# A change to a kernel

A Trainium2 kernel in raw Bass. Each change is traced through the code before it is run; then its result is given, and at the end why.

## The inputs

From the reference program:

~~~python
D_MODEL = 1024
BATCH = 1
SEQ = 256
DEPTH = 2
N_A_LAYERS = DEPTH // 2
N_B_LAYERS = DEPTH - N_A_LAYERS
D_FF = 2816
A_HEADS = 8
A_KEY_DIM = 128
A_VAL_DIM = D_MODEL // A_HEADS
A_FORGET_DIM = A_HEADS * A_KEY_DIM
A_VAL_WIDTH = A_HEADS * A_VAL_DIM
A_IN_WIDTH = 2 * A_FORGET_DIM + 2 * A_VAL_WIDTH
A_CHUNK = 64
B_WINDOWS = (128, 512, 2048)
B_DILATIONS = (1, 4, 16)
B_GROUPS = 3
B_HEADS = 16
B_HEAD_DIM = D_MODEL // B_HEADS
B_QKV_WIDTH = B_GROUPS * B_HEADS * B_HEAD_DIM
B_BLOCK = 128
NUM_BUCKETS = 32
MAX_DISTANCE = 2048
EPS = 1e-6
N_A_LAYERS_2 = DEPTH // 2
N_B_LAYERS_2 = DEPTH - N_A_LAYERS_2
HEAD_DIM = 64
SB_HEADS = D_MODEL // HEAD_DIM
SWA_Q_HEADS = D_MODEL // HEAD_DIM
SWA_KV_HEADS = 4
SWA_GROUP = SWA_Q_HEADS // SWA_KV_HEADS
WINDOW = 128
Q_BLOCK = 128
ROPE_THETA = 10000.0
RMS_EPS = 1e-6
FFN_RES_SCALE = 0.5
_drawn_inputs = setup_inputs
def setup_inputs(seed=0):
    out = dict(first_inputs(seed))
    for name, value in second_inputs(seed + 1).items():
        if name != "x":
            out[name + "_2"] = value
    return out
def setup_inputs(seed=0):
    import zlib
    import numpy as np
    out = dict(_drawn_inputs(seed))
    spreads = {}
    factors = {'k_gain': 3.381,
     'b_q_gain': 3.607,
     'ffn1_norm_2': 6.31,
     'mix_norm_2': 4.928,
     'ffn2_norm_2': 7.312,
     'kv_norm_2': 8.0,
     'swa_sinks_2': 166.074,
     'final_norm_2': 23.987}
    for name, (base, spread) in spreads.items():
        noise = np.random.default_rng([zlib.crc32(name.encode()), seed]).standard_normal(out[name].shape)
        drawn = base * np.exp(spread * noise) if base else spread * noise
        out[name] = __import__('jax').numpy.asarray(drawn.astype(out[name].dtype))
    for name, factor in factors.items():
        out[name] = (out[name] * factor).astype(out[name].dtype)
    return out
~~~

## The kernel

This version passes the check below. Parts that the changes do not touch are left out, as marked.

~~~python
import math
from contextlib import ExitStack
import numpy as np
import concourse.bass as bass
from concourse import mybir
ALU = mybir.AluOpType
ACT = mybir.ActivationFunctionType
AX = mybir.AxisListType
F32 = mybir.dt.float32
F32R = mybir.dt.float32r
I32 = mybir.dt.int32
P = 128
T = 256
D = 1024
KC = D // P
# ... lines 16 to 22 left out
GATE_MIN = 2.0 ** -60
GATE_MAX_IN = 60.0 * math.log(2.0)
NEG = -1e30
HEADS = 16
HD = 64
GROUPS = 3
# ... lines 29 to 34 left out
A_HEADS = 8
# ... lines 36 to 103 left out
def build_program(nc, io, upto=None):
# ... lines 105 to 176 left out
    ROW = 3 * P
# ... lines 178 to 180 left out
    bias_rows = sb("bias_rows", [P, GROUPS, ROW], F32, spare)
# ... lines 182 to 200 left out
    lb = sb("lb", [P, A_HEADS])
    oml = sb("oml", [P, A_HEADS])
    ln_oml = sb("ln_oml", [P, A_HEADS])
    lbt = sb("lbt", [P, 4, A_HEADS])
# ... lines 205 to 244 left out
    ps = ctx.enter_context(nc.psum_tensor("ps", [P, 8, 2 * T], F32))
# ... lines 246 to 268 left out
    lb_exp = sem("lb_exp")
    lb_ready = sem("lb_ready")
    eps_ready = sem("eps_ready")
    bias_in, bias_masked, bias_made, bias_copied, bias_stored = [sem(n) for n in ("bias_in", "bias_masked", "bias_made", "bias_copied", "bias_stored")]
# ... lines 273 to 331 left out
    before = dict(zip(order[1:], order))
# ... lines 333 to 372 left out
    HG_BIAS_BANK = 6
    HG_BIAS_AT = (8, 10, 12)
# ... lines 375 to 429 left out
    DL_UNIT = 3 * GROUPS
    DL_UNITS = HEADS // 4
    DL_SLOTS = DL_UNIT * DL_UNITS
# ... lines 433 to 441 left out
    def dl_projected(point):
        if point == 2 * DL_SLOTS - 1:
            return DL_SLOTS - 1
        if point == 3:
            return 0
        return point // 2 - 1 if point % 2 == 0 and 2 <= point // 2 < DL_SLOTS else None
# ... lines 448 to 514 left out
    sw_oT = [sb(f"sw_oT{n}", [P, KC, T], F32R, region) for n in range(2)]
# ... lines 516 to 520 left out
    SW_UNITS = HEADS // 4
    SW_TICKS = SW_UNITS + NPAIR
# ... lines 523 to 534 left out
    def sw_at(t, offset):
        return [u for u in range(SW_UNITS) if u + offset == t]
    block = ctx.enter_context(nc.Block())
    @block.sync
    def _(sp):
# ... lines 540 to 587 left out
        for layer in layers:
# ... lines 589 to 604 left out
            if layer == "swa":
                twos("swa", (io["swa_w_q_2"][0], 0))
                rows_of("swa_out", io["swa_w_o_2"][0])
# ... lines 608 to 612 left out
    def _(pe):
# ... lines 614 to 700 left out
        def out_slot(name, m, oT, o_base, mid):
# ... lines 702 to 730 left out
        def hgrn():
            st, e = stages["hgrn"], reads["hgrn"]
            def early(t):
                if t == 3:
                    pe.wait_ge(aux_ready, 1)
            def late(t):
# ... lines 737 to 783 left out
            for t in range(HG_TICKS):
# ... lines 785 to 787 left out
                elif t < HG_SLOTS:
                    products(n, n // 2, n % 2, "k8", xg_hi, xg_lo, st["fill"] + t, t % 2,
                             wait_x=(xg_ready, g_before[e]) if t == 0 else None, mid=lambda: early(t))
                else:
                    if t == HG_SLOTS:
                        pe.wait_ge(hg_oln, sum(start + 5 < HG_SLOTS for start in HG_START))
                        pe.wait_ge(bias_copied, GROUPS)
                    out_slot("hgrn_out", t - HG_SLOTS, hg_oT, 0, lambda: late(t))
# ... lines 796 to 803 left out
                late(t)
                if t in HG_BIAS_AT:
                    g = HG_BIAS_AT.index(t)
                    if g:
                        pe.wait_ge(bias_copied, g)
                    else:
                        pe.wait_ge(bias_masked, 2)
                    nc.tensor.matmul(ps[:, HG_BIAS_BANK, 0:ROW], rbx8[:, P * g:P * (g + 1)], onehot[:, ROW * g:ROW * (g + 1)],
                                     start=True, stop=True).then_inc(bias_made, 1)
        def dil():
            st, e, ek = stages["dil"], reads["dil"], reads["dil"] - 1
            def steps(point):
# ... lines 816 to 873 left out
            for t in range(DL_TICKS):
                if t < DL_SLOTS:
# ... lines 876 to 878 left out
                    if values:
                        value_products(n, n // 2, n % 2, "k8", hi, lo, st["fill"] + t, t % 2, mid=lambda: steps(2 * t))
                    else:
                        products(n, n // 2, n % 2, "k8", hi, lo, st["fill"] + t, t % 2,
                                 wait_x=(xg_ready, g_before[e]) if t == 0 else None, mid=lambda: steps(2 * t))
                    if t == 0:
                        sum_squares(e)
                else:
                    if t == DL_SLOTS:
                        pe.wait_ge(dl_ln, 2 * GROUPS * DL_UNITS)
                    out_slot("dil_out", t - DL_SLOTS, dl_oT, 8, lambda: steps(2 * t))
                steps(2 * t + 1)
        def stick():
            st, e = stages["stick"], reads["stick"]
            def early(t):
                for u in sk_sums_at(t):
                    for part, done, last in ((sk_hi, sk_hid, False), (sk_lo, sk_lod, True)):
                        for odd in range(2):
                            pe.wait_ge(done, 2 * u + odd + 1)
                            nc.tensor.matmul(sk_second(sk_all, odd), sk_suffix[:, :], sk_second(part, odd),
                                             start=False, stop=last, skip_group_check=True)
                            nc.tensor.matmul(sk_first(sk_all, odd), sk_suffix[:, :], sk_first(part, odd),
                                             start=False, stop=False, skip_group_check=True)
                            mm = nc.tensor.matmul(sk_first(sk_all, odd)[:, :, P:T], sk_ones[:, :], sk_second(part, odd),
                                                  start=False, stop=last, skip_group_check=True)
                    mm.then_inc(sk_sum, 1)
            def late(t):
# ... lines 906 to 936 left out
            for t in range(SK_TICKS):
                n = st["base"] + t
                if SK_QK <= t < SK_SLOTS:
                    value_products(n, n // 2, n % 2, "k8", xg_hi, xg_lo, st["fill"] + t, t % 2, mid=lambda: early(t))
                elif t < SK_SLOTS:
                    products(n, n // 2, n % 2, "k8", xg_hi, xg_lo, st["fill"] + t, t % 2,
                             wait_x=(xg_ready, g_before[e]) if t == 0 else None, mid=lambda: early(t))
                else:
                    if t == SK_SLOTS:
                        pe.wait_ge(sk_wr, SK_UNITS)
                    out_slot("stick_out", t - SK_SLOTS, sk_oT, 16, lambda: early(t))
                if t == 0:
                    sum_squares(e)
                late(t)
# ... lines 951 to 965 left out
        def swa():
            st, e = stages["swa"], reads["swa"]
            def early(t):
                for u in sw_at(t, 1):
                    pe.wait_ge(evac_done, st["fill"] + u + 3)
                    if u:
                        pe.wait_ge(sw_sin, u)
                    if u > 2:
                        pe.wait_ge(o_ready, 24 + 2 * (u - 2))
                    nc.tensor.matmul(ps[:, SW_OUT, :], const("rot"), sw_t[:, u % 2, :], start=True, stop=True).then_inc(sw_rot, 1)
                for u in sw_at(t, 3):
                    pe.wait_ge(sw_sc0, u + 1)
                    pe.wait_ge(sw_sc1, u + 1)
                    if u + 1 < SW_UNITS:
                        pe.wait_ge(sw_masked, 8 * (u + 2))
                    for a in range(4):
                        for tile in range(2):
                            nc.tensor.transpose(sw_keys0(sw_turn, a)[:, P * tile:P * (tile + 1)], sw_biased(u, a, tile)[:, 0:P], ident)
                        tr = nc.tensor.transpose(sw_keys1(sw_turn, a), sw_biased(u, a, 1)[:, P:T], ident)
                    tr.then_inc(sw_turned, 1)
            def late(t):
                for u in sw_at(t, 3):
# ... lines 988 to 990 left out
                    pe.wait_ge(sw_sin, min(u + 3, SW_UNITS))
# ... lines 992 to 1018 left out
            for t in range(SW_TICKS):
                if t < SW_UNITS:
                    n = st["base"] + t
                    products(n, n // 2, n % 2, "k8", xg_hi, xg_lo, st["fill"] + t, t % 2,
# ... lines 1023 to 1031 stand in the diff
        pe.wait_ge(x_arrived, 16)
        for m in range(NPAIR):
            for c in range(2):
                for t in range(T // P):
                    tr = nc.tensor.transpose(ps[:, X_BANKS[m], T * c + P * t:T * c + P * (t + 1)],
# ... lines 1037 to 1072 left out
    def _(act):
# ... lines 1074 to 1078 left out
        def split_high(n, n2, par, kind, halves=(0, 1)):
# ... lines 1080 to 1082 left out
            for half in halves:
# ... lines 1084 to 1086 left out
                nc.scalar.activation(whi[:, par, off:off + size], raw[:, 2 * par + half, :size], ACT.Copy).then_inc(hi_done, 1)
        def high_x(e, m, fill):
            act.wait_ge(evac_done, fill + 3)
            for which, col in updates[e][1]:
                for c in range(2 * m, 2 * m + 2):
                    nc.scalar.activation(operand[which][0][:, c, :], x[:, c, :], ACT.Copy,
# ... lines 1093 to 1097 left out
            for c in range(2 * m, 2 * m + 2) if e == LAST else ():
                col = GAIN["final_norm_2"] + c
                nc.scalar.activation(fin[:, c, :], x[:, c, :], ACT.Copy, scale=gains[:, col:col + 1]).then_inc(final_y, 1)
# ... lines 1101 to 1108 left out
        def ffn(f):
            st = stages[f"up{f}"]
            def body(i):
# ... lines 1112 to 1116 left out
                nc.scalar.activation(pair(gate[:, :]), wide(UP_BANKS[0], 0), ACT.Copy).then_inc(gate_copied, 1)
# ... lines 1118 to 1129 left out
                nc.scalar.activation(pair(h[:, :]), wide(UP_BANKS[1], 0), ACT.Copy).then_inc(h_copied, 1)
                split_high(*ahead_of(st, i, 1), (1,))
                act.wait_ge(h_made, p + 1)
                nc.scalar.activation(hidden(i, 0), pair(h[:, :]), ACT.Copy).then_inc(hhi_done, 1)
# ... lines 1134 to 1142 left out
        def out_slot(name, m):
            st = stages[name]
            for pair_of in range(NPAIR) if m == NPAIR - 1 else ():
                high_x(update_of[name], pair_of, st["fill"] + pair_of)
            split_high(*ahead_of(st, m // 2, m % 2))
        def hgrn():
# ... lines 1149 to 1168 left out
            def late(t):
                for hd in hg_heads(t, 5):
                    act.wait_ge(hg_oss, hd + 1)
                    if hd:
                        act.wait_ge(hg_on, hd)
                    nc.scalar.activation(hg_rms[:, :], hg_sums(hd), ACT.Ln, scale=1.0 / P, bias=eps[:, :]).then_inc(hg_oln, 1)
                    act.wait_ge(hg_oln, hd + 1)
                    nc.scalar.activation(hg_rms[:, :], hg_rms[:, :], ACT.Exp, scale=-0.5).then_inc(hg_or, 1)
                for u in hg_split(t):
                    act.wait_ge(hg_og, u + 1)
                    nc.scalar.activation(hg_oT[0][:, 2 * u:2 * u + 2, :], hg_out[:, 2 * u:2 * u + 2, :], ACT.Copy).then_inc(hg_ohi, 1)
                for hd in hg_heads(t, 4):
                    act.wait_ge(hg_o, hd + 1)
                    if hd:
                        act.wait_ge(hg_oss, hd)
                    nc.scalar.activation(hg_osq[:, :], ps[:, HG_OUT, 0:T], ACT.Square).then_inc(hg_os2, 1)
                    nc.scalar.activation(hg_out[:, hd, :], ps[:, HG_OUT, 0:T], ACT.Copy).then_inc(hg_oc, 1)
            def store_bias(g, quarter):
                rows = REPEAT // 2
                act.dma_start(bass.AP(bias_dram.tensor, HEADS * P * ROW * g + rows * ROW * quarter, [[4 * rows * ROW, P], [ROW, rows], [1, ROW]]),
                              bias_rows[:, g:g + 1, :].broadcast_to([P, rows, ROW])).then_inc(bias_stored, 16)
            at_mask = CONST_AT["hg_mask"][0]
            act.dma_start(hg_mask[:, :, :].rearrange("p l t -> p (l t)"), io["consts"][:, at_mask:at_mask + (LEVELS - 1) * P]).then_inc(hg_mask_in, 16)
            for t in range(HG_TICKS):
                if t == 1:
                    act.wait_ge(lb_steps, 2)
                    nc.scalar.activation(lbt[:, 0:2, :], lbt[:, 0:2, :], ACT.Exp).then_inc(lb_exp, 1)
                for nth in range(BIAS_STORES):
                    if t == min(HG_BIAS + 2 + nth, HG_TICKS - 4 + nth // 3):
                        if nth % 4 == 0:
                            act.wait_ge(bias_copied, nth // 4 + 1)
                        store_bias(nth // 4, nth % 4)
                if t < HG_SLOTS:
                    u, j = hg_slot(t)
                    n = st["base"] + t
                    if t % 3 == 2 and t - 1 < HG_PAIRED:
                        decays(t - 1)
                    if t == 0:
                        split_high(*ahead_of(st, 0, 0), (0,))
# ... lines 1208 to 1213 stand in the diff
                    if j == 0:
                        sigmoid_exp(3 * u + 1, hg_exp[:, :], hg_exp[:, :], -1.0)
                        sigmoid_end(3 * u + 1, hg_exp[:, :])
                    if j == 1:
# ... lines 1218 to 1221 left out
                        if u == 0:
                            act.wait_ge(lb_ready, 7)
                            nc.scalar.activation(ln_oml[:, :], lbt[:, 3, :], ACT.Ln).then_inc(hg_ln, 1)
# ... lines 1225 to 1235 left out
                        for a in range(2):
                            hd, cols = 2 * u + a, slice(T * a, T * (a + 1))
                            lf = nc.scalar.activation(c[:, cols], c[:, cols], ACT.Ln, scale=oml[:, hd:hd + 1], bias=lb[:, hd:hd + 1])
# ... lines 1239 to 1241 left out
                    if j == 2:
# ... lines 1243 to 1247 left out
                        for tt in range(T // P):
                            op = nc.scalar.activation(hg_v[:, u % 2, tt, :], bank_of(st["fill"] + t)[:, W2 * tt:W2 * (tt + 1)], ACT.Copy,
                                                      scale=r_col[:, tt:tt + 1])
                        op.then_inc(evac_done, 1)
                    if j == 3:
                        sigmoid_exp(HG_QFI + u + 1, hg_gate(u), hg_gate(u), -1.0)
# ... lines 1254 to 1263 stand in the diff
        def dil():
            st = stages["dil"]
            def load_bias(hd):
                src = bass.AP(bias_dram.tensor, hd * P * ROW + P - 1, [[ROW - 1, P], [HEADS * P * ROW, GROUPS], [1, T]])
                act.dma_start(dl_bias[:, hd % 2, :, :], src).then_inc((dl_bias_in0, dl_bias_in1)[hd % 2], 16)
            def steps(point):
                slot = dl_projected(point)
                if slot is not None and not dl_slot(slot)[2]:
                    n = dl_qk_number(slot)
                    act.wait_ge(dl_ss, n + 1)
                    if n:
                        act.wait_ge(dl_qkd, n)
                    nc.scalar.activation(dl_rr[:, :], ps[:, BANK_SUM, :], ACT.Ln, scale=1.0 / HD, bias=eps[:, :]).then_inc(dl_ln, 1)
                    act.wait_ge(dl_ln, n + 1)
                    nc.scalar.activation(dl_rr[:, :], dl_rr[:, :], ACT.Exp, scale=-0.5).then_inc(dl_rrd, 1)
                for two in dl_due(point, DL_PV):
                    u, c = divmod(two, 2)
                    if c == 1:
                        act.wait_ge(dl_pv, two + 1)
                        nc.scalar.activation(flat(dl_oT[0][:, 2 * u:2 * u + 2, :]), ps[:, DL_OUT, :], ACT.Copy).then_inc(dl_ohi, 1)
                for hd in dl_due(point, DL_TURN):
                    act.wait_ge(dl_turned, hd + 1)
                    if hd > 1:
                        act.wait_ge(dl_pv, hd // 2)
                    nc.scalar.activation(dl_PT[:, hd % 2, :], dl_ps, ACT.Copy).then_inc(dl_PTd, 1)
                for hd in dl_due(point, DL_SCORES):
                    act.wait_ge(dl_neg, hd + 1)
                    S = dl_S[:, hd % 2, :]
                    for tile, keys in ((1, T), (0, P)):
                        ex = nc.scalar.activation(dl_blocks(S, keys), dl_blocks(S, keys), ACT.Exp, bias=dl_nmax[:, hd % 2, tile:tile + 1],
                                                  accum_out=dl_sum[:, hd % 2, tile:tile + 1])
                    ex.then_inc(dl_exp, 1)
                    if hd + 2 < HEADS:
                        load_bias(hd + 2)
# ... lines 1298 to 1308 left out
            for t in range(DL_TICKS):
                steps(2 * t)
                if t < DL_SLOTS:
                    n = st["base"] + t
                    split_high(n + 2, (n + 2) // 2, n % 2, kinds[n + 2], (0,))
                    if t == 0:
                        stage_norm("dil")
                        nc.scalar.activation(dl_blk[:, :], const("blk64"), ACT.Copy).then_inc(dl_blkr, 1)
# ... lines 1317 to 1325 stand in the diff
                for u in sk_sums_at(t):
                    act.wait_ge(sk_sum, u + 1)
                    nc.scalar.activation(sk_w[:, u, :], sk_all, ACT.Exp).then_inc(sk_wr, 1)
            def late(t):
                for u in sk_scores_at(t):
                    act.wait_ge(sk_z, u + 1)
                    nc.scalar.activation(sk_e[:, :], sk_all, ACT.Abs).then_inc(sk_abs, 1)
                    act.wait_ge(sk_abs, u + 1)
                    nc.scalar.activation(sk_e[:, :], sk_e[:, :], ACT.Exp, scale=-1.0).then_inc(sk_ex, 1)
                    act.wait_ge(sk_ex, u + 1)
                    for odd in range(2):
                        own = slice(3 * T * odd, 3 * T * (odd + 1))
                        nc.scalar.activation(sk_e[:, own], sk_e[:, own], ACT.Ln, bias=1.0).then_inc(sk_ln, 1)
                    if u:
                        act.wait_ge(sk_sum, u)
                    for odd in range(2):
                        own = slice(3 * T * odd, 3 * T * (odd + 1))
                        act.wait_ge(sk_spd, 2 * u + odd + 1)
                        nc.scalar.activation(sk_hi[:, own], sk_sp[:, own], ACT.Copy).then_inc(sk_hid, 1)
                for u in sk_values_at(t):
                    act.wait_ge(sk_pv, u + 1)
                    nc.scalar.activation(flat(sk_oT[0][:, 2 * u:2 * u + 2, :]), ps[:, SK_OUT, :], ACT.Copy).then_inc(sk_ohi, 1)
            for t in range(SK_TICKS):
                n = st["base"] + t
                early(t)
                if t < SK_SLOTS:
                    if t == 0:
                        split_high(*ahead_of(st, 0, 0), (0,))
                        stage_norm("stick")
                        for tile, name in ((sk_mask, "neg_mask"), (sk_ident, "ident"), (sk_suffix, "neg_suffix"), (sk_ones, "neg_ones")):
                            nc.scalar.activation(tile[:, :], const(name), ACT.Copy).then_inc(sk_const, 1)
                    split_high(n + 2, (n + 2) // 2, n % 2, kinds[n + 2], (0, 1) if t else (1,))
                else:
                    out_slot("stick_out", t - SK_SLOTS)
                late(t)
        def swa_kv():
# ... lines 1362 to 1372 left out
            nc.scalar.activation(flat(kdup[:, :, :]), ps[:, KV_DUP:KV_DUP + 2, :].rearrange("p b n -> p (b n)"), ACT.Copy).then_inc(kv_dupd, 1)
        def swa():
            st = stages["swa"]
            def early(t):
                for u in sw_at(t, 3):
                    act.wait_ge(sw_turned, u + 1)
                    if u:
                        act.wait_ge(sw_pv, u)
                    nc.scalar.activation(sw_PT[:, :], sw_turn, ACT.Copy).then_inc(sw_PTd, 1)
            def late(t):
                for u in sw_at(t, 3):
                    act.wait_ge(sw_pv, u + 1)
                    nc.scalar.activation(flat(sw_oT[0][:, 2 * u:2 * u + 2, :]), ps[:, SW_OUT, :], ACT.Copy).then_inc(sw_ohi, 1)
                for u in sw_at(t, 1):
                    act.wait_ge(sw_neg, u + 1)
                    for a in range(4):
                        for tile in range(2):
                            S = sw_biased(u, a, tile)
                            nc.scalar.activation(S, S, ACT.Exp, bias=sw_nmax[:, u % 2, tile, a:a + 1],
                                                 accum_out=sw_sum[:, u % 2, tile, a:a + 1]).then_inc(sw_exp, 1)
                    act.wait_ge(sw_dm, u + 1)
                    nc.scalar.activation(sw_sink[:, u % 2, :, :], sw_sink[:, u % 2, :, :], ACT.Exp).then_inc(sw_snk, 1)
            for t in range(SW_TICKS):
                early(t)
                if t < SW_UNITS:
                    if t == 0:
# ... lines 1399 to 1408 stand in the diff
        for half in range(2):
            split_high(*slot0(0), (half,))
            for m in range(2 * half, 2 * half + 2):
                high_x(0, m, m)
# ... lines 1413 to 1445 left out
        nc.scalar.activation(out_sb[:, 0, :], ps[:, OUT_TURNED[0]:OUT_TURNED[0] + 2, :].rearrange("p b n -> p (b n)"), ACT.Copy,
                             scale=r[:, LAST % 2, 0:1]).then_inc(final_copied[0], 1)
    @block.vector
    def _(dve):
# ... lines 1450 to 1459 left out
        def update_x(e, m, source, scale):
            if e == 0:
                op = nc.vector.tensor_copy(xpair(m), source)
            else:
                op = nc.vector.scalar_tensor_tensor(xpair(m), source, scale, xpair(m), ALU.mult, ALU.add)
            op.then_inc(evac_done, 1)
        def low_x(e, m):
            uses = updates[e][1]
            for n, (which, col) in enumerate(uses):
                ready = xg_ready if which == "g" else xk_ready
                for c in range(2):
                    dve.wait_ge(xhi_done, g_before[e] + k_before[e] + 2 * (len(uses) * m + n) + c + 1)
                    hi, lo = [o[:, 2 * m + c, :] for o in operand[which]]
                    nc.vector.scalar_tensor_tensor(lo, x[:, 2 * m + c, :], gains[:, col + 2 * m + c:col + 2 * m + c + 1],
                                                   hi.bitcast(F32), ALU.mult, ALU.subtract).then_inc(ready, 1)
        def norm(e, between=None, cols=T, bank=BANK_SUM):
            dve.wait_ge(ss_ready, e + 1)
            nc.vector.tensor_scalar(ms[:, 0:cols], ps[:, bank, 0:cols], 1.0 / D, EPS, ALU.mult, ALU.add).then_inc(ms_ready, 1)
# ... lines 1478 to 1480 left out
            nc.vector.scalar_tensor_tensor(newton[:, 0, 0:cols], r0[:, 0:cols], -0.5, r0[:, 0:cols], ALU.mult, ALU.mult).then_inc(newton_a, 1)
            dve.wait_ge(newton_a, e + 1)
            nc.vector.tensor_tensor(newton[:, 1, 0:cols], newton[:, 0, 0:cols], ms[:, 0:cols], ALU.mult).then_inc(newton_b, 1)
            dve.wait_ge(newton_b, e + 1)
            nc.vector.scalar_tensor_tensor(r[:, e % 2, 0:cols], newton[:, 1, 0:cols], 1.5, r0[:, 0:cols], ALU.add, ALU.mult).then_inc(r_ready, 1)
            dve.wait_ge(r_ready, e + 1)
        def stage_norm(name, between=None):
            if norms[name] != norms.get(before.get(name)):
                norm(norms[name], between)
            elif between:
                between()
        def scaled(out, fill, e, factor=None):
            if factor is None:
                op = nc.vector.tensor_tensor(pair(out), pair(bank_of(fill)), r_of(e), ALU.mult)
            else:
                op = nc.vector.scalar_tensor_tensor(pair(out), pair(bank_of(fill)), factor, r_of(e), ALU.mult, ALU.mult)
            op.then_inc(evac_done, 1)
        def norm_columns(nth, e):
            dve.wait_ge(r_ready, e + 1)
            for tt in range(T // P):
                if tt or nth:
                    dve.wait_ge(r_col_ready, T // P * nth + tt)
                nc.vector.tensor_tensor_reduce(r_diag[:, :], r[:, e % 2, P * tt:P * (tt + 1)], ident, 1.0, 0.0, ALU.mult, ALU.max,
                                               r_col[:, tt:tt + 1]).then_inc(r_col_ready, 1)
            dve.wait_ge(r_col_ready, T // P * (nth + 1))
        def scaled_values(out, fill):
            for tt in range(T // P):
                op = nc.vector.tensor_scalar(out[:, tt, :], bank_of(fill)[:, W2 * tt:W2 * (tt + 1)], r_col[:, tt:tt + 1], None, ALU.mult)
            op.then_inc(evac_done, 1)
        def ffn(f):
            st, e = stages[f"up{f}"], reads[f"up{f}"]
            def body(i):
# ... lines 1513 to 1516 left out
                nc.vector.tensor_tensor(pair(gate[:, :]), wide(UP_BANKS[0], 1), pair(gate[:, :]), ALU.add).then_inc(evac_done, 1)
# ... lines 1518 to 1521 left out
                nc.vector.tensor_tensor(pair(gate[:, :]), pair(gate[:, :]), r_of(e), ALU.mult).then_inc(gate_made, 1)
# ... lines 1523 to 1525 left out
                nc.vector.tensor_scalar(gate_e[:, :], gate_e[:, :], EXP_MAX, 1.0, ALU.min, ALU.add).then_inc(gate_den, 1)
                split_low(*ahead_of(st, i, 1), (0,))
                dve.wait_ge(h_copied, p + 1)
                nc.vector.tensor_tensor(pair(h[:, :]), wide(UP_BANKS[1], 1), pair(h[:, :]), ALU.add).then_inc(evac_done, 1)
                dve.wait_ge(gs_done, p + 1)
                dve.wait_ge(evac_done, st["fill"] + 2 * i + 4)
                nc.vector.tensor_tensor(h[:, :], h[:, :], gate_s[:, :], ALU.mult).then_inc(h_made, 1)
# ... lines 1533 to 1535 left out
            for m in range(NPAIR):
                split_low(*ahead_of(st, m, 0))
                dve.wait_ge(slot_done, at(st, m, 1)[0] + 3)
                nc.vector.scalar_tensor_tensor(pair(xpair(m)), wide(DOWN_BANKS[m % 2], 1), 0.5, pair(xpair(m)), ALU.mult, ALU.add).then_inc(half_added, 1)
                dve.wait_ge(half_added, NPAIR * f + m + 1)
                nc.vector.scalar_tensor_tensor(pair(xpair(m)), wide(DOWN_BANKS[m % 2], 0), 0.5, pair(xpair(m)), ALU.mult, ALU.add).then_inc(evac_done, 1)
# ... lines 1542 to 1544 left out
        def out_slot(name, m):
            st, e = stages[name], update_of[name]
            for pair_of in range(NPAIR) if m == NPAIR - 1 else ():
                if pair_of < NPAIR - 1:
                    dve.wait_ge(out_ready, out_before(name) + pair_of + 1)
                else:
                    dve.wait_ge(slot_done, st["base"] + m + 3)
                update_x(e, pair_of, ps[:, OUT_BANKS[name][pair_of], :], 1.0)
                if pair_of:
                    low_x(e, pair_of - 1)
            if m == NPAIR - 1:
                low_x(e, m)
            split_low(*ahead_of(st, m // 2, m % 2))
        def hgrn():
            st, e = stages["hgrn"], reads["hgrn"]
            def queries(t):
                for hd in hg_queries(t):
# ... lines 1562 to 1564 left out
                    for level in range(LEVELS):
                        op = nc.vector.tensor_tensor(hg_half(hg_E[:, hd % HG_DEEP, level, :], level, 1), hg_half(hg_E[:, hd % HG_DEEP, level, :], level, 1),
                                                     hg_half(q, level, 1), ALU.mult)
# ... lines 1568 to 1592 left out
            def late(t):
                if t != HG_GATE[-1]:
                    split_outputs(t)
                for hd in hg_heads(t, 5):
                    dve.wait_ge(hg_or, hd + 1)
                    nc.vector.scalar_tensor_tensor(hg_out[:, hd, :], hg_out[:, hd, :], aux[:, HG_NORM:HG_NORM + 1], hg_rms[:, :],
                                                   ALU.mult, ALU.mult).then_inc(hg_on, 1)
                if t == HG_GATE[-1]:
                    split_outputs(t)
            nc.vector.memset(rbx[BUCKETS:BUCKETS + 1, :], NEG).then_inc(bias_masked, 1)
            dve.wait_ge(bias_in, 32)
            dve.wait_ge(bias_masked, 1)
            nc.vector.tensor_copy(rbx8[:, :].rearrange("p (n k) -> p n k", k=REPEAT), rbx[:, :].unsqueeze(2).broadcast_to([BUCKETS + 1, GROUPS * HEADS, REPEAT])).then_inc(bias_masked, 1)
            stage_norm("hgrn", lambda: split_low(*ahead_of(st, 0, 0), (0,)))
            norm_columns(0, e)
            for t in range(HG_TICKS):
# ... lines 1609 to 1626 stand in the diff
                        if t:
                            dve.wait_ge(evac_done, st["fill"] + t + 2)
                        if j == 0 and u:
                            dve.wait_ge(hg_qs, u)
                        if j == 1 and u:
                            dve.wait_ge(hg_e, 3 * u)
                        if j == 3:
                            dve.wait_ge((hg_qs, hg_e, hg_gs)[min(u, 2)], (HG_UNITS, HG_QFI, u - 1)[min(u, 2)])
                        scaled(raw_in, st["fill"] + t, e)
                        dve.wait_ge(evac_done, st["fill"] + t + 3)
                        if j == 1:
# ... lines 1638 to 1643 stand in the diff
                        if u == 0:
                            dve.wait_ge(hg_kept, 2)
                        for a in range(2):
                            cols = slice(T * a, T * (a + 1))
                            op = nc.vector.tensor_tensor_scan(c[:, cols], hg_keep[:, :], c[:, cols], 0.0, ALU.mult, ALU.add)
                        op.then_inc(hg_cum, 1)
                        dve.wait_ge(hg_s, 3 * u + 3)
                        dve.wait_ge(hg_cum, u + 1)
                        for a in range(2):
                            hd, cols = 2 * u + a, slice(T * a, T * (a + 1))
                            nc.vector.scalar_tensor_tensor(ck[:, cols], ck[:, cols], ln_oml[:, hd:hd + 1], c[:, cols],
                                                           ALU.subtract, ALU.add).then_inc(hg_ckd, 1)
                        if u:
                            split_low(n + 1, (n + 1) // 2, (n + 1) % 2, kinds[n + 1], (1,))
                    if t % 3 == 2 or t == HG_SLOTS - 1:
                        copies(t)
                    queries(t)
                    split_low(n + 2, (n + 2) // 2, n % 2, kinds[n + 2], (1,) if t == 0 else (0,) if j == 1 and u else (0, 1))
                    if t % 3 != 2 and t < HG_SLOTS - 1:
                        copies(t)
                    if t == 0:
# ... lines 1665 to 1669 left out
                        nc.vector.tensor_tensor(lbt[:, 2, :], l0, l1, ALU.max).then_inc(lb_ready, 1)
                        dve.wait_ge(lb_ready, 1)
                        nc.vector.tensor_tensor(lbt[:, 0, :], l0, lbt[:, 2, :], ALU.subtract).then_inc(lb_steps, 1)
                        nc.vector.tensor_tensor(lbt[:, 1, :], l1, lbt[:, 2, :], ALU.subtract).then_inc(lb_steps, 1)
                    late(t)
                else:
                    queries(t)
                    copies(t)
                    late(t)
                    out_slot("hgrn_out", t - HG_SLOTS)
        def dil():
            st, e, ek = stages["dil"], reads["dil"], reads["dil"] - 1
            def steps(point):
                slot = dl_projected(point)
                if slot is not None and not dl_slot(slot)[2]:
# ... lines 1685 to 1687 left out
                    if j % 2 == 0:
                        if u:
                            dve.wait_ge(dl_scored, 4 * u)
                        op = nc.vector.scalar_tensor_tensor(dl_q[:, g, :], dl_t[:, slot % 2, :], q_gain[:, g:g + 1],
                                                            dl_rr[:, :], ALU.mult, ALU.mult)
                    else:
                        if u > 1:
                            dve.wait_ge(dl_scored, 4 * (u - 1))
                        op = nc.vector.scalar_tensor_tensor(dl_k[:, u % 2, g, :], dl_t[:, slot % 2, :], aux[:, HG_NORM + 1 + g:HG_NORM + 2 + g],
                                                            dl_rr[:, :], ALU.mult, ALU.mult)
# ... lines 1698 to 1704 left out
                for hd in dl_due(point, DL_SCALE):
                    dve.wait_ge(dl_exp, hd + 1)
                    nc.vector.reciprocal(dl_rcp[:, hd % 2, :], dl_sum[:, hd % 2, :]).then_inc(dl_rd, 1)
                    dve.wait_ge(dl_rd, hd + 1)
                    own = dl_S[:, hd % 2, 0:GROUPS * T]
                    nc.vector.tensor_scalar(own, own, dl_rcp[:, hd % 2, 1:2], None, ALU.mult).then_inc(dl_sc1, 1)
                for hd in dl_due(point, DL_SCORES):
# ... lines 1712 to 1716 left out
                    for tile, keys in ((1, T), (0, P)):
                        nc.vector.tensor_tensor_reduce(dl_blocks(S, keys), dl_scores(hd, keys), dl_bias[:, hd % 2, :, T - keys:T],
                                                       1.0, -3.0e38, ALU.add, ALU.max, dl_max[:, hd % 2, tile:tile + 1]).then_inc(dl_biased, 1)
                    dve.wait_ge(dl_biased, 2 * hd + 2)
                    nc.vector.tensor_scalar(dl_nmax[:, hd % 2, :], dl_max[:, hd % 2, :], -1.0, None, ALU.mult).then_inc(dl_neg, 1)
            nc.vector.tensor_scalar(q_gain[:, :], aux[:, HG_NORM + 1 + GROUPS:HG_NORM + 1 + 2 * GROUPS], HD ** -0.5, None, ALU.mult).then_inc(q_gain_ready, 1)
# ... lines 1723 to 1725 left out
            for t in range(DL_TICKS):
                steps(2 * t)
                if t < DL_SLOTS:
# ... lines 1729 to 1731 left out
                    if values:
# ... lines 1733 to 1735 left out
                        steps(2 * t + 1)
# ... lines 1737 to 1742 left out
                    if not values:
# ... lines 1744 to 1748 left out
                        if u and j == 0:
                            steps(2 * t + 1)
                    split_low(n + 2, (n + 2) // 2, n % 2, kinds[n + 2], (1,))
                else:
                    out_slot("dil_out", t - DL_SLOTS)
                if t >= DL_SLOTS or (not dl_slot(t)[2] and not (u and j == 0)):
                    steps(2 * t + 1)
        def stick():
            st, e = stages["stick"], reads["stick"]
            def late(t):
                for u in sk_scores_at(t):
                    for odd in range(2):
                        own = slice(3 * T * odd, 3 * T * (odd + 1))
                        dve.wait_ge(sk_ln, 2 * u + odd + 1)
                        nc.vector.scalar_tensor_tensor(sk_sp[:, own], sk_all[:, own], 0.0, sk_e[:, own], ALU.max, ALU.add).then_inc(sk_spd, 1)
                    if u:
                        dve.wait_ge(sk_sum, u)
                    for odd in range(2):
                        own = slice(3 * T * odd, 3 * T * (odd + 1))
                        dve.wait_ge(sk_hid, 2 * u + odd + 1)
                        nc.vector.tensor_tensor(sk_lo[:, own], sk_sp[:, own], sk_hi[:, own].bitcast(F32), ALU.subtract).then_inc(sk_lod, 1)
                for u in sk_values_at(t):
                    dve.wait_ge(sk_ohi, u + 1)
                    nc.vector.tensor_tensor(flat(sk_oT[1][:, 2 * u:2 * u + 2, :]), ps[:, SK_OUT, :],
                                            flat(sk_oT[0][:, 2 * u:2 * u + 2, :]).bitcast(F32), ALU.subtract).then_inc(o_ready, 2)
            stage_norm("stick", lambda: split_low(*ahead_of(st, 0, 0), (0,)))
            norm_columns(2, e)
            for t in range(SK_TICKS):
                n = st["base"] + t
                if t >= SK_SLOTS:
                    out_slot("stick_out", t - SK_SLOTS)
                    late(t)
# ... lines 1781 to 1796 left out
                late(t)
        def swa_kv():
# ... lines 1799 to 1811 left out
            nc.vector.tensor_tensor(pair(kv_s[:, :]), pair(ps[:, KV_ROT, :]), rope_of(1), ALU.mult).then_inc(kv_sin, 1)
            dve.wait_ge(kv_cos, 1)
            dve.wait_ge(kv_sin, 1)
            nc.vector.tensor_tensor(kv_c[:, :], kv_c[:, :], kv_s[:, :], ALU.add).then_inc(kv_sum, 1)
            split_low(*ahead_of(st, 0, 1))
        def swa():
            st, e = stages["swa"], reads["swa"]
            def early(t):
                for u in sw_at(t, 1):
                    dve.wait_ge(sw_rot, u + 1)
                    if u:
                        dve.wait_ge(sw_qr, u)
                    nc.vector.tensor_tensor(pair(sw_s[:, :]), pair(ps[:, SW_OUT, :]), rope_of(1), ALU.mult).then_inc(sw_sin, 1)
                    dve.wait_ge(sw_cos, u + 1)
                    dve.wait_ge(sw_sin, u + 1)
                    if u > 1:
                        dve.wait_ge(sw_scored, u - 1)
                    nc.vector.tensor_tensor(sw_q[:, u % 2, :], sw_c[:, u % 2, :], sw_s[:, :], ALU.add).then_inc(sw_qr, 1)
            def late(t):
                for u in sw_at(t, 3):
                    dve.wait_ge(sw_ohi, u + 1)
                    nc.vector.tensor_tensor(flat(sw_oT[1][:, 2 * u:2 * u + 2, :]), ps[:, SW_OUT, :],
                                            flat(sw_oT[0][:, 2 * u:2 * u + 2, :]).bitcast(F32), ALU.subtract).then_inc(o_ready, 2)
                for u in sw_at(t, 1):
                    dve.wait_ge(sw_scored, u + 1)
                    if u > 1:
                        dve.wait_ge(sw_turned, u - 1)
                    for a in range(4):
                        for tile in range(2):
                            keys = T if tile else P
                            nc.vector.tensor_tensor_reduce(sw_biased(u, a, tile), sw_scores(a, tile), swa_mask[:, T - keys:T], 1.0,
                                                           sinks[:, 4 * u + a:4 * u + a + 1], ALU.add, ALU.max,
                                                           sw_max[:, u % 2, tile, a:a + 1]).then_inc(sw_masked, 1)
                    dve.wait_ge(sw_masked, 8 * u + 8)
                    nc.vector.tensor_scalar(sw_nmax[:, u % 2, :, :], sw_max[:, u % 2, :, :], -1.0, None, ALU.mult).then_inc(sw_neg, 1)
                    dve.wait_ge(sw_neg, u + 1)
                    nc.vector.tensor_tensor(sw_sink[:, u % 2, :, :], sw_nmax[:, u % 2, :, :],
                                            sinks[:, 4 * u:4 * u + 4].unsqueeze(1).broadcast_to([P, 2, 4]), ALU.add).then_inc(sw_dm, 1)
            def last(t):
                for u in sw_at(t, 2):
                    dve.wait_ge(sw_snk, u + 1)
                    dve.wait_ge(sw_exp, 8 * u + 8)
                    nc.vector.tensor_tensor(sw_den[:, u % 2, :, :], sw_sum[:, u % 2, :, :], sw_sink[:, u % 2, :, :], ALU.add).then_inc(sw_dn, 1)
                    dve.wait_ge(sw_dn, u + 1)
                    nc.vector.reciprocal(sw_rcp[:, u % 2, :, :], sw_den[:, u % 2, :, :]).then_inc(sw_rd, 1)
                    dve.wait_ge(sw_rd, u + 1)
                    own = sw_S[:, u % 2, 0:4 * T].rearrange("p (a k) -> p a k", a=4)
                    nc.vector.tensor_tensor(own, own, sw_rcp[:, u % 2, 1, :].unsqueeze(2).broadcast_to([P, 4, T]), ALU.mult).then_inc(sw_sc1, 1)
            stage_norm("swa", lambda: split_low(*ahead_of(st, 0, 0), (0,)))
            for t in range(SW_TICKS):
                early(t)
                last(t)
                if t < SW_UNITS:
# ... lines 1865 to 1869 left out
                late(t)
                if t < SW_UNITS:
                    split_low(*ahead_of(st, t // 2, t % 2), (0, 1) if t else (1,))
                else:
                    out_slot("swa_out", t - SW_UNITS)
# ... lines 1875 to 1906 left out
        for half in range(2):
            nc.vector.tensor_scalar(out_sb[:, 1, D // 2 * half:D // 2 * (half + 1)], ps[:, OUT_TURNED[2 + half], :], r[:, LAST % 2, 1:2], None,
                                    ALU.mult).then_inc(final_copied[1], 1)
    @block.gpsimd
    def _(pool):
        pool.sem_inc(gr_done, 1)
        pool.sem_inc(hT_ready, 1)
        def add_squares(e, m):
            pool.wait_ge(acc_done, NPAIR * e + m)
            pool.wait_ge(sq_done, (NPAIR - 1) * e + m)
            nc.gpsimd.tensor_tensor(acc[:, :], acc[:, :], squares_of[m][:, :], ALU.add).then_inc(acc_done, 1)
        def ffn(f):
            st, e = stages[f"up{f}"], reads[f"up{f}"]
            pool.wait_ge(r_ready, e + 1)
            with pool.Fori(0, FPAIRS) as i:
                p = FPAIRS * f + i
                pool.wait_ge(gate_made, p + 1)
                nc.gpsimd.tensor_tensor(pair(gate_r[:, :]), pair(gate[:, :]), r_of(e), ALU.mult).then_inc(gr_done, 1)
                pool.wait_ge(gr_done, p + 2)
                pool.wait_ge(sig_ready, p + 1)
                nc.gpsimd.tensor_tensor(gate_s[:, :], gate_r[:, :], gate_s[:, :], ALU.mult).then_inc(gs_done, 1)
# ... lines 1928 to 1934 left out
        def hgrn():
# ... lines 1936 to 1939 left out
            for t in range(HG_TICKS):
                for u in range(HG_UNITS):
                    if t == HG_QFI + u + 1:
# ... lines 1943 to 1945 left out
                        nc.gpsimd.tensor_tensor(hg_g[:, :], hg_raw[u % 2][:, :], hg_gate(u), ALU.mult).then_inc(hg_gs, 1)
                if t % 3 == 2 and t < HG_QFI:
# ... lines 1948 to 1951 left out
                    nc.gpsimd.tensor_tensor(hg_q[:, u % 2, :], hg_raw[0][:, :], hg_exp[:, :], ALU.mult).then_inc(hg_qs, 1)
# ... lines 1953 to 1965 left out
                for u in hg_units(t, 0):
# ... lines 1967 to 1969 left out
                    nc.gpsimd.tensor_tensor(out, out, hg_g[:, :], ALU.mult).then_inc(hg_og, 1)
            out_stage("hgrn_out")
        def dil():
            st = stages["dil"]
            for point in range(2 * DL_TICKS):
                for hd in dl_due(point, DL_SCALE):
                    pool.wait_ge(dl_rd, hd + 1)
                    own = dl_S[:, hd % 2, GROUPS * T:]
                    nc.gpsimd.tensor_tensor(own, own, dl_rcp[:, hd % 2, 0:1].broadcast_to([P, GROUPS * P]), ALU.mult).then_inc(dl_sc0, 1)
# ... lines 1979 to 1981 left out
        def swa_kv():
# ... lines 1983 to 1985 left out
            nc.gpsimd.tensor_tensor(pair(kv_c[:, :]), pair(kv_t[:, :]), rope_of(0), ALU.mult).then_inc(kv_cos, 1)
        def swa():
            st = stages["swa"]
            for u in range(SW_UNITS + 1):
                if u < SW_UNITS:
# ... lines 1991 to 1993 left out
                    nc.gpsimd.tensor_tensor(pair(sw_c[:, u % 2, :]), pair(sw_t[:, u % 2, :]), rope_of(0), ALU.mult).then_inc(sw_cos, 1)
                if u:
                    pool.wait_ge(sw_rd, u)
                    own = sw_S[:, (u - 1) % 2, 4 * T:6 * T].rearrange("p (a k) -> p a k", a=4)
                    nc.gpsimd.tensor_tensor(own, own, sw_rcp[:, (u - 1) % 2, 0, :].unsqueeze(2).broadcast_to([P, 4, P]), ALU.mult).then_inc(sw_sc0, 1)
            out_stage("swa_out")
# ... lines 2000 to 2040 left out
~~~

## The check

Each version is built for the chip and then run in the instruction-level simulator with its race detector on. The run must end, and the outputs must be finite and agree with the reference within bounds. A version can fail by a data race, a semaphore race, a deadlock, NaN or inf, wrong values, a read of memory that it has not written, or a refusal by the build. The simulator fills memory that was never written with NaN and refuses most reads of bytes that still belong to an earlier tile.

## Change 1, to the kernel above

~~~diff
--- before.py
+++ after.py
@@ -1023,9 +1023,13 @@
                              wait_x=(xg_ready, g_before[e]) if t == 0 else None, mid=lambda: early(t))
                     if t == 0:
                         sum_squares(e)
+                elif t < SW_UNITS + 2:
+                    out_slot("swa_out", t - SW_UNITS, sw_oT, 24, lambda: early(t))
                 else:
-                    out_slot("swa_out", t - SW_UNITS, sw_oT, 24, lambda: early(t))
-                late(t)
+                    early(t)
+                    out_slot("swa_out", t - SW_UNITS, sw_oT, 24, lambda: late(t))
+                if t < SW_UNITS + 2:
+                    late(t)
         pe.wait_ge(const_in, 16)
         pe.wait_ge(rows_arrived, 16)
         nc.tensor.transpose(ps[:, BANK_SUM, 0:FIRST_ROWS], rows_in[0:FIRST_ROWS, :], ident[0:FIRST_ROWS, 0:FIRST_ROWS]).then_inc(rows_turned, 1)
@@ -1208,6 +1212,10 @@
                         stage_norm("hgrn")
                     else:
                         split_high(n + 2, (n + 2) // 2, n % 2, kinds[n + 2], (0,))
+                    if t - 1 in HG_BIAS_AT:
+                        g = HG_BIAS_AT.index(t - 1)
+                        act.wait_ge(bias_made, g + 1)
+                        nc.scalar.activation(bias_rows[:, g, :], ps[:, HG_BIAS_BANK, 0:ROW], ACT.Copy).then_inc(bias_copied, 1)
                     if j != 1 or u == 0:
                         split_high(n + 2, (n + 2) // 2, n % 2, kinds[n + 2], (1,))
                     late(t)
@@ -1254,10 +1262,6 @@
                         sigmoid_end(HG_QFI + u + 1, hg_gate(u))
                     if t % 3 == 0:
                         decays(t)
-                    if t - 1 in HG_BIAS_AT:
-                        g = HG_BIAS_AT.index(t - 1)
-                        act.wait_ge(bias_made, g + 1)
-                        nc.scalar.activation(bias_rows[:, g, :], ps[:, HG_BIAS_BANK, 0:ROW], ACT.Copy).then_inc(bias_copied, 1)
                 else:
                     late(t)
                     out_slot("hgrn_out", t - HG_SLOTS)
@@ -1317,9 +1321,12 @@
                     if not dl_slot(t)[2]:
                         squared(t)
                     split_high(n + 2, (n + 2) // 2, n % 2, kinds[n + 2], (1,))
-                else:
+                if t == DL_SLOTS + 2:
+                    steps(2 * t + 1)
+                if t >= DL_SLOTS:
                     out_slot("dil_out", t - DL_SLOTS)
-                steps(2 * t + 1)
+                if t != DL_SLOTS + 2:
+                    steps(2 * t + 1)
         def stick():
             st = stages["stick"]
             def early(t):
@@ -1399,10 +1406,10 @@
                         split_high(*ahead_of(st, 0, 0), (0,))
                         stage_norm("swa")
                     split_high(*ahead_of(st, t // 2, t % 2), (0, 1) if t else (1,))
-                elif t < SW_UNITS + 2:
+                elif t < SW_UNITS + 1:
                     out_slot("swa_out", t - SW_UNITS)
                 late(t)
-                if t >= SW_UNITS + 2:
+                if t >= SW_UNITS + 1:
                     out_slot("swa_out", t - SW_UNITS)
         act.wait_ge(gains_ready, 1)
         act.wait_ge(eps_ready, 1)
@@ -1609,18 +1616,6 @@
                 if t < HG_SLOTS:
                     u, j = hg_slot(t)
                     n = st["base"] + t
-                    if t == 1:
-                        dve.wait_ge(lb_exp, 1)
-                        nc.vector.tensor_tensor(lbt[:, 2, :], lbt[:, 0, :], lbt[:, 1, :], ALU.add).then_inc(lb_ready, 1)
-                        dve.wait_ge(lb_ready, 2)
-                        nc.vector.reciprocal(lbt[:, 3, :], lbt[:, 2, :]).then_inc(lb_ready, 1)
-                        dve.wait_ge(lb_ready, 3)
-                        nc.vector.tensor_tensor(lbt[:, 2, :], lbt[:, 0, :], lbt[:, 3, :], ALU.mult).then_inc(lb_ready, 1)
-                        nc.vector.tensor_tensor(oml[:, :], lbt[:, 1, :], lbt[:, 3, :], ALU.mult).then_inc(lb_ready, 1)
-                        dve.wait_ge(lb_ready, 5)
-                        nc.vector.tensor_scalar(lb[:, :], lbt[:, 2, :], GATE_MIN, None, ALU.max).then_inc(lb_ready, 1)
-                        nc.vector.tensor_scalar(lbt[:, 3, :], oml[:, :], GATE_MIN, None, ALU.max).then_inc(lb_ready, 1)
-                        dve.wait_ge(lb_ready, 7)
                     if j != 2:
                         raw_in = hg_raw[(0, 1, None, u % 2)[j]][:, :]
                         dve.wait_ge(slot_done, n + 3)
@@ -1638,6 +1633,18 @@
                             nc.vector.tensor_scalar(raw_in, raw_in, GATE_MAX_IN, -GATE_MAX_IN, ALU.min, ALU.max).then_inc(hg_d, 2)
                         else:
                             nc.vector.tensor_scalar(hg_exp[:, :] if j == 0 else hg_gate(u), raw_in, -GATE_MAX_IN, None, ALU.max).then_inc(hg_d, 1)
+                    if t == 1:
+                        dve.wait_ge(lb_exp, 1)
+                        nc.vector.tensor_tensor(lbt[:, 2, :], lbt[:, 0, :], lbt[:, 1, :], ALU.add).then_inc(lb_ready, 1)
+                        dve.wait_ge(lb_ready, 2)
+                        nc.vector.reciprocal(lbt[:, 3, :], lbt[:, 2, :]).then_inc(lb_ready, 1)
+                        dve.wait_ge(lb_ready, 3)
+                        nc.vector.tensor_tensor(lbt[:, 2, :], lbt[:, 0, :], lbt[:, 3, :], ALU.mult).then_inc(lb_ready, 1)
+                        nc.vector.tensor_tensor(oml[:, :], lbt[:, 1, :], lbt[:, 3, :], ALU.mult).then_inc(lb_ready, 1)
+                        dve.wait_ge(lb_ready, 5)
+                        nc.vector.tensor_scalar(lb[:, :], lbt[:, 2, :], GATE_MIN, None, ALU.max).then_inc(lb_ready, 1)
+                        nc.vector.tensor_scalar(lbt[:, 3, :], oml[:, :], GATE_MIN, None, ALU.max).then_inc(lb_ready, 1)
+                        dve.wait_ge(lb_ready, 7)
                     else:
                         c, ck = hg_c[:, u % 2, :], hg_ck[:, u % 2, :]
                         dve.wait_ge(hg_lf, u + 1)
~~~

### Trace

1. Hunks in order.
 - PE swa: slots t = SW_UNITS, SW_UNITS+1 keep `early` as mid. Later slots issue `early(t)` first and pass `late(t)` as mid. PSUM SW_OUT, sw_turn, sw_PT, sw_oT.
 - ACT hgrn: the copy `bias_rows[:, g, :]` from bank 6, with its `bias_made` wait and `bias_copied` increment, moves to an earlier place in the same slot.
 - ACT hgrn: the old place is removed.
 - ACT dil: in slot DL_SLOTS+2, `steps(2t+1)` precedes `out_slot`. Elsewhere the order stays.
 - ACT swa: slot SW_UNITS+1 now runs `late(t)` before `out_slot`.
 - DVE hgrn: the `if t == 1:` lower-bound block (lbt, oml, lb, lb_ready 2 to 7) is removed from before `if j != 2:`.
 - DVE hgrn: the same block is inserted after the body of `if j != 2:` and before `else:`.

2. PE swa. SW_UNITS = 16 // 4 = 4 and SW_TICKS = 4 + NPAIR. With KC = 8 and `high_x` walking channels 2m and 2m+1, NPAIR is 4, so t runs 0 to 7. `sw_at(t, 1)` holds for t = 1..4 and `sw_at(t, 3)` for t = 3..6. For t = 4, 5 the order is out_slot with early inside, then late, as before. For t = 6, early(6) issues the transposes for u = 3 and late(6) runs inside out_slot. Can late(6) wait on something that out_slot must first give? Its printed wait is `pe.wait_ge(sw_sin, min(u + 3, SW_UNITS))`, which is 4, and DVE gives that in its early(4). The rest of `late` and the body of `out_slot` (702 to 730) are left out, so the position of mid among the reads of sw_oT cannot be read. t = 7 has no unit in either list that is printed. Nothing printed breaks here.

3. ACT bias copy. HG_BIAS_AT = (8, 10, 12), so the copies occur at t = 9, 11, 13. PE issues the bias matmul after `late(t)` at t = 8, 10, 12 with `.then_inc(bias_made, 1)`, each before any PE work of the next slot. Does PE wait at t = 8 for something ACT gives after the moved copy? At t = 10 PE waits `bias_copied` >= 1, given by ACT in t = 9. The matmul's operands are rbx8, covered for g = 0 by `bias_masked` >= 2, and the one-hot rows. PE slots up to 8 may need ACT splits for their weights. The ACT copy precedes only the second half `split_high(n + 2, ..., (1,))` of slot 9, which serves slot 11. No cycle is visible. The readers of bias_rows are the `store_bias` DMAs, which wait `bias_copied` >= nth // 4 + 1. This closes on the pair bias_made, bias_copied.

4. ACT dil. At t = DL_SLOTS + 2 `steps` comes before out_slot. DL_UNIT = 9, DL_UNITS = 4, DL_SLOTS = 36, so this is t = 38, point 77. out_slot at m = 2 skips `high_x` (only m = NPAIR - 1 = 3 runs it) and is one `split_high`. Steps may wait on dl_turned, dl_pv, dl_neg from PE and DVE. PE's `out_slot("dil_out", 2, ...)` takes `steps(76)` as mid and then issues `steps(77)`. The split for m = 2 feeds slot work ahead of it, at n + 2 by the style of `ahead_of`, which itself is left out. No printed line shows that PE needs it first.

5. ACT swa. At t = 5, `late(5)` handles u = 2: it waits `sw_pv` >= 3 and copies SW_OUT. Then out_slot m = 1 splits weights. PE late(5) gives sw_pv after its own out_slot m = 1. The split made at m = 1 is for a later slot, again through the unseen `ahead_of`. This stays open on unseen lines only, with no visible cycle.

6. DVE hgrn, the last two hunks. The indentation is the same for `if j != 2:`, the inserted `if t == 1:` and the `else:`. In the old text `else:` belonged to `if j != 2`, so the scan branch ran only for j == 2. In the new text `if j != 2:` ends before the inserted `if t == 1:`, and the `else:` pairs with `if t == 1`. The scan branch therefore runs in every slot with t != 1, t = 0 included, whatever j is.

7. The first trip, t = 0 on DVE. If j is 0, the first body waits `slot_done`, scales into hg_raw and adds hg_d. Then t is not 1, so the else body runs: `dve.wait_ge(hg_lf, u + 1)`. With u = 0 that is hg_lf >= 1. Could hg_lf reach 1 from elsewhere at this point? Its producer is the ACT Ln, `lf = nc.scalar.activation(c[:, cols], ..., ACT.Ln, scale=oml..., bias=lb...)`, inside `if j == 1:`. The increment itself is on a left-out line after `lf`. Before it, for u == 0, ACT executes `act.wait_ge(lb_ready, 7)`.

8. Who raises lb_ready to 7? One increment comes from DVE after the else body at t = 0: `nc.vector.tensor_tensor(lbt[:, 2, :], l0, l1, ALU.max).then_inc(lb_ready, 1)`. The other six come from the block in DVE's t == 1: add, reciprocal, two mults, two maxes. All seven stand later in DVE's own instruction stream than the wait of step 7.

9. A second lock in the same loop: ACT at t == 1 starts with `act.wait_ge(lb_steps, 2)`. Both lb_steps increments are at the end of DVE's t = 0 slot, after the else body. So ACT cannot pass the head of t = 1 while DVE stands at hg_lf >= 1.

10. Does the result depend on the left-out `hg_slot`? If slot 0 had another j, the wait on hg_lf would still stand, since the else depends on t alone, and the Ln still needs lb_ready 7. A queue does not pass a wait that stands in front, since the waiting sequencer holds its own stream. The Trainium skill's page "Debugging Trainium Hangs" names an unsatisfiable set of semaphore waits as a usual cause of a kernel hang. The cycle is DVE on hg_lf, ACT on lb_steps, and lb_steps behind DVE's wait.

11. Can another fault come before it? The changes to dil and swa, and the moved bias copy at t = 9, all lie after hgrn's t = 0 on the DVE and ACT streams. At t = 0 the else body's names c, ck, n and u are all bound, and hg_c and hg_ck have the same indices as before, so the Python runs. The wrong scans that later slots would make are never executed. Code before hgrn is unchanged.

12. Forecast: the certain fault on every schedule is the rebound `else:`, which puts DVE on hg_lf >= 1 in slot 0 while the only path to hg_lf runs through lb_steps and lb_ready increments behind that wait. The kernel should stop there, in the simulator or at an earlier cycle check. The reorderings in swa and dil rank below it, being unproven and met later.

Verdict before the run: it deadlocks (chance of passing: 2 in 100).

### Result

The version deadlocked.

~~~text
DeadlockException: Deadlock detected!
simulate(): machine quiescent with 53 timeline(s) still parked — deadlock:
  core 0 I-11441: parked on SemWait { wait: SyncWait { sync_type: semaphore, id: 119, ant_name: Some("lb_steps"), wait_mode: sem_ge_imm, wait_value: Some(2), wait_reg: None }, receive_overhead_ns: 8 }
  core 0 I-14307: parked on SemWait { wait: SyncWait { sync_type: semaphore, id: 171, ant_name: Some("hg_lf"), wait_mode: sem_ge_imm, wait_value: Some(1), wait_reg: None }, receive_overhead_ns: 11 }
  core 0 I-17099: parked on SemWait { wait: SyncWait { sync_type: semaphore, id: 173, ant_name: Some("hg_ckd"), wait_mode: sem_ge_imm, wait_value: Some(1), wait_reg: None }, receive_overhead_ns: 35 }
[cut]
~~~

## Trying a fix

Steps 6 to 9 found this: `else:` rebound to `if t == 1:`. I-14307 is DVE at `hg_lf` 1, I-11441 is ACT at `lb_steps` 2; I-17099 at `hg_ckd` 1 follows. The list is cut. A repair must tie the scan to j == 2 and keep the moved block.

~~~diff
--- before.py
+++ after.py
@@ -1646,5 +1646,5 @@
                         nc.vector.tensor_scalar(lbt[:, 3, :], oml[:, :], GATE_MIN, None, ALU.max).then_inc(lb_ready, 1)
                         dve.wait_ge(lb_ready, 7)
-                    else:
+                    if j == 2:
                         c, ck = hg_c[:, u % 2, :], hg_ck[:, u % 2, :]
                         dve.wait_ge(hg_lf, u + 1)
~~~

With `if j == 2:` the scan again runs only in its own slots, so DVE ends slot 0, raises `lb_steps` to 2 and later `lb_ready` to 7, which lets ACT reach `hg_lf`. No count changes, and the moved block still follows the evacuation. What remains is a fault the lock hid: the bias copy or the dil and swa reorderings, which rest partly on left-out lines. None shows a cycle in print, so a pass is likely. Chance of passing: 88 in 100.

The patched version passed the check.

The pass confirms that the branch tied to `j == 2` cures the lock; the patched version was not run on a chip. It adds no wait and gives up nothing of the change: the lower-bound block still stands after the evacuation. The moved bias copy and the dil and swa reorderings passed with it, but no run tested one of them alone, and the try leaned on left-out lines for them.

## Why change 1 failed

The deciding rule is Python's, read from the code: an `else:` belongs to the nearest preceding `if` at its own indentation. Before the change that was `if j != 2:`, so the scan's wait was reached only in slots whose j is 2. Waits that stand in front of the increments they depend on never end. A chip would hang as well, by the code.

The trace in hindsight. The forecast was right. Step 6 decided it, by pairing the `else:` with the inserted `if t == 1`; steps 7 to 9 built the cycle.

One clause of step 3 is false: the moved bias copy does not precede only the second-half split. Between its new place and its old one also stand `late(t)`, the `j` branches and `decays(t)` of the same slot. Step 11 is loose about the streams: the first hunk changes swa on PE, and no hunk changes dil or swa on DVE. The verdict rests on neither.

The increment of hg_lf stands on a left-out line, so step 7 inferred its producer from the assignment to `lf`; the parked waits agree with that. Steps 2, 4 and 5 rested on left-out lines: `ahead_of`, the body of PE's `out_slot`, and the part of PE's `late` where step 5 places the increment of `sw_pv`. The patched version keeps those reorderings and the moved bias copy, so its pass shows that together they hold in the simulator.

To carry over. When a block that begins with `if` is moved to just before an `else:` at the same indentation, check which `if` the `else` now belongs to, then run slot 0 through the branch to see what it waits on.
